# A change to a kernel

A Trainium2 kernel in raw Bass. Each change is traced through the code before it is run; then its result is given, and at the end why.

## The inputs

From the reference program:

~~~python
D_MODEL = 1024
BATCH = 1
SEQ = 256
DEPTH = 1
N_BRANCH = 4
BRANCH_W = D_MODEL // 4
HEAD_DIM = 64
POOL_WINDOWS = (2, 4, 8, 16)
POOL_GROUP = BRANCH_W // len(POOL_WINDOWS)
FOX_HEADS = BRANCH_W // HEAD_DIM
DSA_HEADS = BRANCH_W // HEAD_DIM
IDX_HEADS = 4
IDX_DIM = 64
DSA_TOPK = 256
CONV_W = 31
CONV_CH = BRANCH_W
N_GROUPS = 4
EXPERTS_PER_GROUP = 4
N_EXPERTS = N_GROUPS * EXPERTS_PER_GROUP
TOP_K_INNER = 2
D_FF_EXPERT = D_MODEL // 2
Q_BLOCK = 128
LN_EPS = 1e-5
NEG_INF = -1e30
DEEPNORM_ALPHA = (2.0 * DEPTH) ** 0.25
DEEPNORM_BETA = (8.0 * DEPTH) ** -0.25
SPLIT_SIZES = (
    BRANCH_W,
    FOX_HEADS * HEAD_DIM,
    FOX_HEADS * HEAD_DIM,
    FOX_HEADS * HEAD_DIM,
    FOX_HEADS,
    DSA_HEADS * HEAD_DIM,
    HEAD_DIM,
    HEAD_DIM,
    IDX_HEADS * IDX_DIM,
    IDX_DIM,
    IDX_HEADS,
    2 * CONV_CH,
    N_BRANCH * D_MODEL,
)
P_TOTAL = sum(SPLIT_SIZES)
kernel_name = "hybrid_pool_fox_dsa_conv_hmoe_deepnorm"
def setup_inputs(seed: int = 0) -> dict:
    key = jax.random.key(seed)
    ks = jax.random.split(key, 32)
    L, D = DEPTH, D_MODEL
    f32 = jnp.float32
    nrm = lambda k, shape, s: (jax.random.normal(k, shape, f32) * s)
    return {
        "x": nrm(ks[0], (BATCH, SEQ, D), 1.0),
        "ln_in_g": 1.0 + nrm(ks[1], (D,), 0.05),
        "ln_in_b": nrm(ks[2], (D,), 0.05),
        "w_in": nrm(ks[3], (L, D, P_TOTAL), D ** -0.5),
        "b_forget": 3.0 + nrm(ks[4], (L, FOX_HEADS), 0.5),
        "b_gate": nrm(ks[5], (L, N_BRANCH * D), 0.1),
        "pool_w": nrm(ks[6], (L, len(POOL_WINDOWS), POOL_GROUP, POOL_GROUP), POOL_GROUP ** -0.5),
        "pool_scale": 1.0 + nrm(ks[7], (L, BRANCH_W), 0.1),
        "conv_dw": nrm(ks[8], (L, CONV_W, CONV_CH), CONV_W ** -0.5),
        "conv_b": nrm(ks[9], (L, CONV_CH), 0.02),
        "conv_ln_g": 1.0 + nrm(ks[10], (L, CONV_CH), 0.05),
        "conv_ln_b": nrm(ks[11], (L, CONV_CH), 0.05),
        "w_branch": nrm(ks[12], (L, N_BRANCH, BRANCH_W, D), BRANCH_W ** -0.5),
        "w_out": nrm(ks[13], (L, D, D), D ** -0.5 * DEEPNORM_BETA),
        "ln1_g": 1.0 + nrm(ks[14], (L, D), 0.05),
        "ln1_b": nrm(ks[15], (L, D), 0.05),
        "router_g": nrm(ks[16], (L, D, N_GROUPS), D ** -0.5),
        "router_g_b": nrm(ks[17], (L, N_GROUPS), 0.01),
        "router_e": nrm(ks[18], (L, D, N_EXPERTS), D ** -0.5),
        "router_e_b": nrm(ks[19], (L, N_EXPERTS), 0.01),
        "expert_w_gate": nrm(ks[20], (L, N_EXPERTS, D, D_FF_EXPERT), D ** -0.5),
        "expert_w_up": nrm(ks[21], (L, N_EXPERTS, D, D_FF_EXPERT), D ** -0.5),
        "expert_w_down": nrm(ks[22], (L, N_EXPERTS, D_FF_EXPERT, D), D_FF_EXPERT ** -0.5 * DEEPNORM_BETA),
        "ln2_g": 1.0 + nrm(ks[23], (L, D), 0.05),
        "ln2_b": nrm(ks[24], (L, D), 0.05),
    }
def setup_inputs(seed=0):
    import zlib
    import numpy as np
    out = dict(_drawn_inputs(seed))
    spreads = {}
    factors = {'b_forget': 37.096,
     'b_gate': 3.403,
     'conv_b': 5.38,
     'conv_ln_g': 3.383,
     'conv_ln_b': 5.323,
     'router_g_b': 24.32,
     'router_e_b': 24.201}
    for name, (base, spread) in spreads.items():
        noise = np.random.default_rng([zlib.crc32(name.encode()), seed]).standard_normal(out[name].shape)
        drawn = base * np.exp(spread * noise) if base else spread * noise
        out[name] = __import__('jax').numpy.asarray(drawn.astype(out[name].dtype))
    for name, factor in factors.items():
        out[name] = (out[name] * factor).astype(out[name].dtype)
    return out
~~~

## The kernel

This version passes the check below. Parts that the changes do not touch are left out, as marked.

~~~python
import concourse.bass as bass
from concourse import mybir
from contextlib import ExitStack
def hybrid_trunk_kernel(nc: bass.Bass, a: dict, out: bass.AP):
    F32 = mybir.dt.float32
    I32 = mybir.dt.int32
    ALU = mybir.AluOpType
    ACT = mybir.ActivationFunctionType
    AX = mybir.AxisListType
    P = 128
    T, D = a["x"].shape[1], a["x"].shape[2]
    TB = T // P
    KC = D // P
    HALF = 512
    BW = D // 4
# ... lines 16 to 19 left out
    PADP = 16
    NB = 4
    NG = a["router_g"].shape[2]
    NE = a["router_e"].shape[2]
    EPG = NE // NG
# ... lines 25 to 30 stand in the diff
    TOPK = min(256, T // 4)
    ROUNDS = TOPK // 8
    NEG = -1e30
    TAKEN = -3e38
    EPS = 1e-5
    ALPHA = 2.0 ** 0.25
# ... lines 37 to 39 left out
    sizes = dict(pool=BW, fq=BW, fk=BW, fv=BW, ff=NH, dq=BW, dk=DH, dv=DH, iq=BW, ik=DH, iw=NH,
                 conv=2 * BW, gate=NB * D)
# ... lines 42 to 69 left out
    with ctx:
        def sb(name, shape, dt=F32):
            return ctx.enter_context(nc.sbuf_tensor(name, shape, dt))
        def sem(name):
            return ctx.enter_context(nc.semaphore(name))
        SLOTS = 6
        RING = 8
        with ExitStack() as rooms:
            rounded = [rooms.enter_context(nc.sbuf_tensor(f"rounded{i}", [P, KC * HALF], mybir.dt.float32r))
# ... lines 79 to 83 left out
        place = {0: 0, 1: KC * HALF, 2: 0, 3: 0}
        def early(part, shape, rows=P):
            n = 1
            for d in shape:
                n *= d
            at = place[part]
            place[part] += n
            assert place[part] <= (1 if part == 0 else 2) * KC * HALF
            v = (xflat if part == 3 else gflat)[0:rows, at:at + n]
            if len(shape) == 2:
                v = v.rearrange("p (a b) -> p a b", b=shape[1])
            if len(shape) == 3:
                v = v.rearrange("p (a b c) -> p a b c", b=shape[1], c=shape[2])
            return v
        hT = sb("hT", [P, KC, T])
        lnp = sb("lnp", [P, 2, D])
        hn = sb("hn", [P, TB, D])
        work = sb("work", [P, TB, D])
# ... lines 102 to 104 left out
        ident = sb("ident", [P, P])
        tri = sb("tri", [P, 3 * P])
        ln1p = sb("ln1p", [P, 2, D])
# ... lines 108 to 112 left out
        slot_no = sb("slot_no", [P, CAP])
# ... lines 114 to 129 left out
        glu = early(3, [2, T])
        hpad = early(3, [2, PADC + T])
        convy = early(3, [2, T])
        brT = early(3, [NB, 2, T])
        fs = sb("fs", [P, 6, TB, NH])
        lsb = early(0, [TB, NH, P])
        cq = sb("cq", [P, TB, NH])
        fbias0 = early(1, [NH, P])
        fbias1 = early(1, [NH, T])
        rel = early(0, [NH, T])
        score = [sb(f"score{b}", [P, (b + 1) * P]) for b in range(TB)]
        top8 = sb("top8", [P, 8])
        logit = [lflat[:, 2 * T:D].rearrange("p (h k) -> p h k", h=NH), early(3, [NH, T])]
        alibi = lflat[:, D:2 * D].rearrange("p (h k) -> p h k", h=NH)
        probT = early(3, [2, NH * P])
        tmp = probT
        smx = sb("smx", [P, 2, TB, 3, NH])
        stats = sb("stats", [P, TB, 2, 6])
# ... lines 148 to 166 stand in the diff
        bank = ctx.enter_context(nc.psum_tensor("bank", [P, 8, HALF], F32))
        def pair_bank(i):
            return bank[:, i:i + 2, :].rearrange("p a (j k) -> p (a j) k", j=2)
        s_x = [sem(f"x_loaded{t}") for t in range(TB)]
        s_vin = sem("ln_in_rows_loaded")
# ... lines 172 to 174 left out
        s_slot = [sem(f"slot{i}_loaded") for i in range(RING)]
        s_lnp = sem("ln_params_loaded")
# ... lines 177 to 235 left out
        s_mix = sem("branch_merged")
# ... lines 237 to 244 left out
        s_h1 = sem("layer1_output_ready")
        s_rtT = sem("router_logits_by_channel_in_psum")
        s_rtTo = sem("router_logits_by_channel_out")
        s_rt = sem("router_logits_in_psum")
        s_re = sem("router_exp_argument")
        s_rex = sem("router_exp_done")
        s_mask = sem("expert_mask_ready")
        s_rank = sem("ranks_in_psum")
# ... lines 253 to 264 stand in the diff
        m_u = sem("expert_up_in_psum")
        m_silu = sem("expert_silu_done")
        m_h = sem("expert_hidden_ready")
        m_hT = sem("expert_hidden_turned")
        m_hTo = sem("expert_hidden_turned_out")
        m_cT = sem("combine_turned")
# ... lines 271 to 281 stand in the diff
        s_shift = sem("last_mean_over_std_ready")
        s_zlast = sem("last_half_block_normalised")
        s_fin = sem("output_rows_ready")
        s_fin2 = sem("last_half_block_ready")
        s_out = sem("output_stored")
# ... lines 287 to 291 left out
        FIRST = [0] * RING
# ... lines 293 to 298 left out
        def slot(name, cols=HALF):
# ... lines 300 to 337 left out
        def _(sp):
            for t in range(TB):
                sp.dma_start(work[:, t, :], x_v[:, t, :]).then_inc(s_x[t], 16)
# ... lines 341 to 356 left out
            def load_bgate(t):
# ... lines 358 to 361 left out
                sp.dma_start(bgate[:, t % 2, :],
                             a["b_gate"][0][c:c + HALF].partition_broadcast(P)).then_inc(s_bg[t % 2], 16)
            for t in range(8):
# ... lines 365 to 367 left out
                sp.dma_start(slot(f"g{t}"), w_in[:, :, c:c + HALF]).then_inc(s_slot[SLOT[f"g{t}"]], 16)
# ... lines 369 to 382 left out
            sp.wait_ge(s_mix, 4 * NB)
            for e in range(RING - SLOTS):
# ... lines 385 to 391 left out
            def load_pairs(body, half, first):
                for n in range(first, BODY * 6):
                    pair, part = divmod(n, 6)
                    before, bpart = divmod(n - RING + BODY * 6, 6)
                    sp.wait_ge(PART_USED[bpart], body * BODY + before - BODY + 1)
                    load_part(sp, n % RING, half * BODY + pair, part)
            load_pairs(0, 0, RING)
            load_pairs(1, 1, 0)
            sp.wait_ge(s_np, 1)
            npass = sp.value_load(npass_i[0:1, 0:1], min_val=1, max_val=PASSES)
            with sp.If(npass > 1):
                with sp.Fori(1, npass) as again:
# ... lines 404 to 411 stand in the diff
            sp.dma_start(out_v[:, 1, 0:HALF], work[:, 1, 0:HALF]).then_inc(s_out, 16)
            sp.wait_ge(s_fin2, 1)
            sp.dma_start(out_v[:, 1, HALF:D], work[:, 1, HALF:D]).then_inc(s_out, 16)
            sp.wait_ge(s_out, 16 * 3)
        @block.gpsimd
        def _(pool):
            n = [0]
            def link(ins):
                n[0] += 1
                ins.then_inc(s_pch, 1)
                pool.wait_ge(s_pch, n[0])
            link(pool.memset(ident[:, :], 0.0))
            pool.affine_select(out=ident[:, :], in_=ident[:, :], compare_op=ALU.not_equal, fill=1.0, base=0,
# ... lines 425 to 444 left out
            def affine(t, dst, lnp, done):
                link(pool.tensor_tensor(dst[:, t, :], work[:, t, :], lnp[:, 0, :], ALU.mult))
                pool.tensor_tensor(dst[:, t, :], dst[:, t, :], lnp[:, 1, :], ALU.add).then_inc(done, 1)
# ... lines 448 to 450 left out
            pool.dma_start(rbias[:, 0:NG], a["router_g_b"][0].partition_broadcast(P)).then_inc(s_small, 16)
            pool.dma_start(rbias[:, NG:NG + NE], a["router_e_b"][0].partition_broadcast(P)).then_inc(s_small, 16)
# ... lines 453 to 455 left out
            pool.wait_ge(s_lnp, 32)
# ... lines 457 to 464 left out
            for name in ("s_val", "s_conv"):
                for q in range(4):
                    c = slice(q * QUARTER, (q + 1) * QUARTER)
                    pool.wait_ge(s_whi[name], q + 1)
                    pool.tensor_tensor(rounded[SLOT[name]][:, c], ring[:, SLOT[name], c],
                                       rounded[ROUNDED_AT[name]][:, c], ALU.subtract).then_inc(s_wlo[name], 1)
            def tile_rest(t):
                for q in range(4):
                    c = slice(q * QUARTER, (q + 1) * QUARTER)
                    pool.wait_ge(s_hi, 4 * t + q + 1)
                    pool.tensor_tensor(rounded[SLOT[f"g{t}"]][:, c], ring[:, SLOT[f"g{t}"], c],
                                       rounded[tile_part(t, 0)][:, c], ALU.subtract).then_inc(s_lo[1], 1)
            def gate_bias(t):
                dq, nb = divmod(t, NB)
                pool.wait_ge(s_bg[t % 2], 16 * (t // 2 + 1))
                pool.wait_ge(s_gout, 2 * (t + 1))
                g = gates[:, dq, :].rearrange("p (t n c) -> p t n c", t=TB, n=NB)[:, :, nb, :]
                pool.tensor_tensor(g, g, bgate[:, t % 2, :].unsqueeze(1).broadcast_to([P, TB, HALF]),
                                   ALU.add).then_inc(s_gbias, 1)
# ... lines 484 to 487 left out
            for q in range(4):
                c = slice(q * QUARTER, (q + 1) * QUARTER)
                pool.wait_ge(s_wbhi, q + 1)
                pool.tensor_tensor(rounded[SLOT["wb1"]][:, c], ring[:, SLOT["wb1"], c],
                                   rounded[WB_PART[1][0]][:, c], ALU.subtract).then_inc(s_wblo[1], 1)
            for j in range(2):
                for q in range(4):
                    c = slice(q * QUARTER, (q + 1) * QUARTER)
# ... lines 496 to 510 stand in the diff
            def root(t):
                nln[0] += 1
                act.wait_ge(s_var, nln[0])
                act.activation(mv[:, t, 3:4], mv[:, t, 2:3], ACT.Sqrt).then_inc(s_std, 1)
            def turned_rows(t, turned, bk, gain, bias, done, k0=0):
# ... lines 516 to 525 left out
            act.dma_start(bforget[:, :], a["b_forget"][0].partition_broadcast(P)).then_inc(s_bf, 16)
            act.dma_start(lnp[:, 0, :], a["ln_in_g"].partition_broadcast(P)).then_inc(s_lnp, 16)
            act.dma_start(lnp[:, 1, :], a["ln_in_b"].partition_broadcast(P)).then_inc(s_lnp, 16)
# ... lines 529 to 544 left out
            act.activation(iqT[:, :, :], u, ACT.Copy).then_inc(s_uout["iq"], 1)
# ... lines 546 to 552 left out
            act.activation(hT_part[0], hT[:, :, :], ACT.Copy).then_inc(s_hThi, 1)
# ... lines 554 to 563 left out
            act.activation(misc[:, :, :], u[:, :, 0:DH + 2 * NH], ACT.Copy).then_inc(s_uout["misc"], 1)
# ... lines 565 to 568 left out
            act.activation(dqT[:, :, :], u, ACT.Copy, scale=SCALE).then_inc(s_uout["dq"], 1)
# ... lines 570 to 584 left out
            act.activation(fqT[:, :, :], u, ACT.Copy, scale=SCALE).then_inc(s_uout["fq"], 1)
            u = unit("fk")
            act.activation(fkT[:, :, :], u, ACT.Copy).then_inc(s_uout["fk"], 1)
            unit_rounded("s_conv", 6)
            u = unit("fv")
            act.activation(fv[:, :, :], u, ACT.Copy).then_inc(s_uout["fv"], 1)
# ... lines 591 to 600 left out
            def turned(kc):
# ... lines 602 to 607 left out
                act.activation(probT[:, kc, :], bank[:, 6, :], ACT.Copy).then_inc(s_pTo, 1)
            def branch(i):
                act.wait_ge(s_pv, 2 * (i + 1))
                act.activation(brT[:, 1 + i], bank[:, 7, :].rearrange("p (j t) -> p j t", j=2),
                               ACT.Copy).then_inc(s_att, 1)
            def gate_out(t, b):
# ... lines 614 to 616 left out
                act.activation(g[:, b, nb, :], bank[:, b, :], ACT.Copy).then_inc(s_gout, 1)
# ... lines 618 to 620 left out
            act.activation(poolv[:, :, PADP:PADP + T], u, ACT.Copy).then_inc(s_uout["pool"], 1)
# ... lines 622 to 676 left out
            act.dma_start(ln1p[:, 0, :], a["ln1_g"][0].partition_broadcast(P)).then_inc(s_lnp, 16)
            act.dma_start(ln1p[:, 1, :], a["ln1_b"][0].partition_broadcast(P)).then_inc(s_lnp, 16)
# ... lines 679 to 693 left out
            def merged_rounded(i):
                act.wait_ge(s_mT, i + 1)
                act.activation(merged_part[0][:, 2 * i:2 * i + 2, :],
                               bank[:, 4 + i % 2, :].rearrange("p (c t) -> p c t", c=2), ACT.Copy)\
                    .then_inc(s_mTo, 1)
            def w_out_rounded(j, quarters):
                loaded(act, f"wo{j}")
                for q in quarters:
                    c = slice(q * QUARTER, (q + 1) * QUARTER)
                    act.activation(rounded[WO_PART[j][0]][:, c], ring[:, SLOT[f"wo{j}"], c], ACT.Copy)\
                        .then_inc(s_wohi, 1)
            act.wait_ge(s_up, 2 * NB)
# ... lines 706 to 708 left out
            act.wait_ge(s_up, 4 * NB)
            w_out_rounded(1, range(0, 2))
            merged_rounded(2)
            w_out_rounded(1, range(2, 4))
            merged_rounded(3)
            root(0)
            turned_rows(0, s_zT, 4, "ln1_g", "ln1_b", s_h1Ta)
# ... lines 716 to 736 stand in the diff
            act.activation(work[:, 1, HALF:D], acc[:, 1, HALF:D], ACT.Identity, bias=mv[:, 1, 5:6],
                           scale=mv[:, 1, 4:5]).then_inc(s_zlast, 1)
        @block.tensor
        def _(pe):
            def stay_warm(bk, n):
                for _ in range(n):
                    pe.transpose(bank[:, bk, 0:P], ident[:, :], ident[:, :])
# ... lines 744 to 746 left out
            pe.transpose(bank[:, 4, 0:NIN], vrows[0:NIN, :], ident[0:NIN, 0:NIN]).then_inc(s_vT, 1)
            def turn_rows(ready, bk, done):
                for t in range(TB):
                    pe.wait_ge(ready, t + 1)
                    for k in range(KC):
                        c = k % (KC // 2)
                        last = pe.transpose(bank[:, bk + 2 * t + k // (KC // 2), c * P:(c + 1) * P],
                                            work[:, t, k * P:(k + 1) * P], ident[:, :])
# ... lines 755 to 835 left out
            pe.transpose(bank[:, 7, 0:NROW], vrows[:, :], ident[0:NROW, 0:NROW]).then_inc(s_vT, 1)
# ... lines 837 to 958 left out
            def turn_merged(i):
                pe.wait_ge(s_mix, 8 * (i // 2 + 1))
# ... lines 961 to 970 left out
            def out_part(j, t, k0, k1):
                if k0 == 0:
                    pe.wait_ge(s_mix, 13 + 2 * t + j)
# ... lines 974 to 985 left out
            for dq in range(2):
                w = [rounded_slot(i) for i in WB_PART[dq]]
                for t in range(TB):
                    for n in range(NB):
                        if i < 2:
                            pe.wait_ge(s_gout, 16)
                        if t == 0:
                            pe.wait_ge(s_wblo[dq], n + 1)
                            pe.wait_ge(s_brlo, NB if n == 3 else NB - 1)
                        if i >= 4:
                            pe.wait_ge(s_mix, i - 3)
# ... lines 997 to 1016 left out
            for t in range(TB):
# ... lines 1018 to 1020 left out
                for k in range(KC):
                    last = pe.matmul(bank[0:NG + NE, t, 0:P], rw[:, k, :], hT[:, k, t * P:(t + 1) * P],
                                     start=(k == 0), stop=(k == KC - 1))
                last.then_inc(s_rtT, 1)
            for t in range(TB):
                pe.wait_ge(s_rtTo, t + 1)
                last = pe.transpose(bank[:, 2, t * 32:t * 32 + NG + NE], lgT[0:NG + NE, t * P:(t + 1) * P],
                                    ident[0:NG + NE, 0:NG + NE])
# ... lines 1029 to 1031 left out
            mask = rt[:, 12, :, :]
            o = bank[:, 1, 0:TB * NE]
            pe.matmul(o[:, 0:TB * NE], tri[:, P:2 * P], mask.rearrange("p t e -> p (t e)"),
                      start=True, stop=False)
            pe.matmul(o[:, NE:2 * NE], tri[:, 2 * P:3 * P], mask[:, 0, :], start=False, stop=True)\
                .then_inc(s_rank, 1)
# ... lines 1038 to 1116 stand in the diff
            def chain(ins):
                n[0] += 1
                ins.then_inc(s_dch, 1)
                return n[0]
            def link(ins):
                dve.wait_ge(s_dch, chain(ins))
            nln = [0]
            def half_stats(t, src, i):
                link(dve.bn_stats(stats[:, t, i, :], src))
            def row_var(t, parts):
                link(dve.bn_aggr(mv[:, t, 0:2], stats[:, t, 0:parts, :]))
                dve.tensor_scalar(mv[:, t, 2:3], mv[:, t, 1:2], EPS, None, ALU.add).then_inc(s_var, 1)
            def row_stats(t, src, width):
                parts = (width + HALF - 1) // HALF
                for i in range(parts):
                    w = width // parts
                    last = dve.bn_stats(stats[:, t, i, :], src[:, i * w:(i + 1) * w])
                link(last)
                row_var(t, parts)
# ... lines 1136 to 1144 left out
            for t in range(TB):
                inverse_std(t)
                normalise(t, work[:, t, :], work[:, t, :]).then_inc(s_z, 1)
# ... lines 1148 to 1162 left out
            dve.tensor_tensor(hT_part[1], hT[:, :, :], hT_part[0], ALU.subtract).then_inc(s_hTlo, 1)
# ... lines 1164 to 1176 left out
            dve.tensor_scalar(fs[:, 3], fs[:, 2], 1.0, None, ALU.add).then_inc(s_ls, 1)
# ... lines 1178 to 1199 left out
            def tile_rest(t):
                for q in range(4):
                    c = slice(q * QUARTER, (q + 1) * QUARTER)
                    dve.wait_ge(s_hi, 4 * t + q + 1)
                    dve.tensor_tensor(rounded[SLOT[f"g{t}"]][:, c], ring[:, SLOT[f"g{t}"], c],
                                      rounded[tile_part(t, 0)][:, c], ALU.subtract).then_inc(s_lo[0], 1)
# ... lines 1206 to 1208 left out
            dve.scalar_tensor_tensor(out=fs[:, 5], in0=fs[:, 0], scalar=0.0, in1=fs[:, 4],
                                     op0=ALU.min, op1=ALU.subtract).then_inc(s_lsb, 1)
# ... lines 1211 to 1223 left out
            dve.scalar_tensor_tensor(out=fbias1[:, :, :], in0=pair_bank(0), scalar=-1.0,
                                     in1=causal[:, :].unsqueeze(1).broadcast_to([P, NH, T]),
                                     op0=ALU.mult, op1=ALU.add).then_inc(s_cumo, 1)
# ... lines 1227 to 1287 left out
            dve.tensor_tensor(hpad[:, :, PADC:PADC + T], bank[:, 3, :].rearrange("p (c t) -> p c t", c=2),
                              glu[:, :, :], ALU.mult).then_inc(s_uout["conva"], 1)
# ... lines 1290 to 1337 left out
            for q in range(4):
                c = slice(q * QUARTER, (q + 1) * QUARTER)
                link(dve.tensor_copy(rounded[WB_PART[0][0]][:, c], ring[:, SLOT["wb0"], c]))
                dve.tensor_tensor(rounded[SLOT["wb0"]][:, c], ring[:, SLOT["wb0"], c],
                                  rounded[WB_PART[0][0]][:, c], ALU.subtract).then_inc(s_wblo[0], 1)
            dve.wait_ge(s_cbr, 1)
            split_branch(3)
            def merged_rest(i):
                dve.wait_ge(s_mTo, i + 1)
                c = slice(2 * i, 2 * i + 2)
                dve.tensor_tensor(merged_part[1][:, c, :],
                                  bank[:, 4 + i % 2, :].rearrange("p (c t) -> p c t", c=2),
                                  merged_part[0][:, c, :], ALU.subtract).then_inc(s_mTlo, 1)
            i = 0
            for dq in range(2):
                g = gates[:, dq, :].rearrange("p (t n c) -> p t n c", t=TB, n=NB)
                for t in range(TB):
# ... lines 1355 to 1357 left out
                    for nb in range(NB):
# ... lines 1359 to 1362 left out
                        if nb:
                            link(ins)
                            dve.tensor_tensor(o, o, tmp[:, nb % 2, :], ALU.add).then_inc(s_mix, 1)
                        else:
                            ins.then_inc(s_mix, 1)
                        i += 1
                        dve.wait_ge(s_mix, i)
# ... lines 1370 to 1381 left out
            for t in range(TB):
# ... lines 1383 to 1386 left out
                normalise(t, work[:, t, :], work[:, t, :]).then_inc(s_z1, 1)
            turned_rows(1, s_zT, 4, "ln1_g", "ln1_b", s_h1Td)
            for t in range(TB):
                dve.wait_ge(s_rtT, t + 1)
                dve.tensor_copy(lgT[0:NG + NE, t * P:(t + 1) * P], bank[0:NG + NE, t, 0:P]).then_inc(s_rtTo, 1)
            dve.wait_ge(s_rt, 1)
            R = [rt[:, i] for i in range(16)]
# ... lines 1394 to 1399 left out
            def first_max(v, val, hot, s):
# ... lines 1401 to 1404 left out
                link(dve.tensor_tensor(hot, s, rv[:, 2, :].unsqueeze(2).broadcast_to([P, rows, EPG]),
# ... lines 1406 to 1412 left out
            link(dve.scalar_tensor_tensor(out=v2, in0=hot1, scalar=TAKEN, in1=v1, op0=ALU.mult, op1=ALU.add))
            first_max(v2, rv[:, 1, :], hot2, s4)
            hotg4 = hot1.rearrange("p (t r) j -> p t r j", t=TB)[:, :, 0, :].unsqueeze(3)\
                .broadcast_to([P, TB, NG, EPG])
            link(dve.tensor_tensor(chosen, hot1, hot2, ALU.add))
            dve.tensor_tensor(R[12].rearrange("p t (g j) -> p t g j", g=NG), hotg4, by_group(chosen),
                              ALU.mult).then_inc(s_mask, 1)
            top = rv[:, :, :].rearrange("p i (t r) -> p i t r", t=TB)
            link(dve.tensor_tensor(R[7][:, :, 0:NG], lg[:, :, 0:NG],
                                   top[:, 0, :, 0:1].broadcast_to([P, TB, NG]), ALU.subtract))
            dve.tensor_tensor(R[7][:, :, NG:NG + NR], top[:, 1], top[:, 0], ALU.subtract).then_inc(s_re, 1)
# ... lines 1424 to 1440 stand in the diff
            dispatch(0)
            dve.wait_ge(s_rex, 1)
            e2 = R[8][:, :, NG + 1:NG + NR]
            link(dve.tensor_reduce(R[10][:, :, 0], R[8][:, :, 0:NG], AX.X, ALU.add))
            link(dve.tensor_scalar(R[10][:, :, 1:NR], e2, 1.0, None, ALU.add))
            link(dve.reciprocal(R[10][:, :, 0:NR], R[10][:, :, 0:NR]))
            link(dve.tensor_tensor(R[9][:, :, 0:NG], R[10][:, :, 1:NR],
                                   R[10][:, :, 0:1].broadcast_to([P, TB, NG]), ALU.mult))
            link(dve.tensor_tensor(R[9][:, :, NG:2 * NG], R[9][:, :, 0:NG], e2, ALU.mult))
            for hot, c in ((hot1, 0), (hot2, NG)):
                link(dve.tensor_tensor(by_group(hot), by_group(hot), R[9][:, :, c:c + NG].unsqueeze(3)
                                       .broadcast_to([P, TB, NG, EPG]), ALU.mult))
            link(dve.tensor_tensor(by_group(hot1), by_group(hot1), by_group(hot2), ALU.add))
            link(dve.tensor_tensor(R[13].rearrange("p t (g j) -> p t g j", g=NG), hotg4, by_group(hot1),
                                   ALU.mult))
            dve.memset(npass_f[:, 0:1], 1.0)
            dve.wait_ge(s_tot, 1)
            link(dve.tensor_reduce(npass_f[:, 6:7], bank[:, 7, 0:NE], AX.X, ALU.max))
            for q in range(1, PASSES):
                last = dve.tensor_scalar(npass_f[:, q:q + 1], npass_f[:, 6:7], CAP * q + 0.5, None, ALU.is_gt)
# ... lines 1461 to 1467 stand in the diff
                for t in range(TB):
# ... lines 1469 to 1528 stand in the diff
                .then_inc(s_shift, 1)
            scaled(0, slice(0, D))
            scaled(1, slice(0, HALF))
_INS = ["x", "ln_in_g", "ln_in_b", "w_in", "b_forget", "b_gate", "pool_w", "pool_scale", "conv_dw", "conv_b",
        "conv_ln_g", "conv_ln_b", "w_branch", "w_out", "ln1_g", "ln1_b", "router_g", "router_g_b",
        "router_e", "router_e_b", "expert_w_gate", "expert_w_up", "expert_w_down", "ln2_g", "ln2_b"]
# ... lines 1535 to 1551 left out
~~~

## The check

Each version is built for the chip and then run in the instruction-level simulator with its race detector on. The run must end, and the outputs must be finite and agree with the reference within bounds. A version can fail by a data race, a semaphore race, a deadlock, NaN or inf, wrong values, a read of memory that it has not written, or a refusal by the build. The simulator fills memory that was never written with NaN and refuses most reads of bytes that still belong to an earlier tile.

## Change 1, to the kernel above

~~~diff
--- before.py
+++ after.py
@@ -25,6 +25,7 @@
     DFF = a["expert_w_gate"].shape[3]
     FC = DFF // P
     PAIRS = NE // 2
+    GROUPS = NE // 4
     BODY = 4
     CAP = 64
     PASSES = T // CAP
@@ -148,19 +149,30 @@
         mv = sb("mv", [P, TB, 6])
         lgT = early(2, [T])
         lg = early(2, [TB, NG + NE])
-        xg = early(2, [KC, P])
+        xg = early(2, [KC, 2 * P])
         rt = early(2, [16, TB, NE])
         rq = early(2, [5, TB * (NG + NE)])
         rv = early(2, [3, TB * (NG + 1)])
-        rankp = early(2, [PASSES * PAIRS + 1, TB, 2])
-        wpair = early(2, [PASSES * PAIRS, TB, 2])
-        disp = early(2, [TB, 2, CAP])
-        dispw = early(2, [TB, 2, CAP])
-        comb = early(2, [TB * P])
+        rankp = early(2, [PASSES * GROUPS + 1, TB, 4])
+        wpair = early(2, [PASSES * PAIRS + 1, TB, 2])
+        wcur = early(2, [TB, 2])
+        wslot = early(2, [1])
         silu_g = early(2, [DFF])
+        assert place[2] <= KC * HALF
+        moe_r = rounded[RING + 1]
+        moe_at = [0]
+        def moe_rounded(n):
+            moe_at[0] += n
+            return moe_r[:, moe_at[0] - n:moe_at[0]]
+        disp = moe_rounded(TB * 4 * CAP).rearrange("p (t e s) -> p t e s", t=TB, e=4)
+        comb = moe_rounded(2 * TB * P).rearrange("p (i n) -> p i n", i=2)
+        yhi = moe_rounded(D)
+        ylo = moe_rounded(D)
+        place[2] = KC * HALF + moe_at[0]
         hexp = early(2, [DFF])
         hexT = early(2, [FC * P])
-        yexp = early(2, [D])
+        h1lo = rounded[RING + 2][:, 0:TB * D].rearrange("p (t n) -> p t n", t=TB)
+        h1hi = rounded[RING + 2][:, TB * D:2 * TB * D].rearrange("p (t n) -> p t n", t=TB)
         npass_f = sb("npass_f", [P, 8])
         npass_i = sb("npass_i", [P, 1], I32)
         acc = hn
@@ -253,12 +265,14 @@
         s_tot = sem("expert_totals_in_psum")
         s_tab = sem("tables_ready")
         s_np = sem("passes_known")
+        s_h1hi = sem("layer1_output_rounded")
+        s_h1lo = sem("layer1_output_rest_rounded")
+        m_zero = sem("first_merge_operands_cleared")
         m_disp = sem("dispatch_ready")
-        m_dispw = sem("weighted_dispatch_ready")
+        m_wcur = sem("pair_weights_copied")
         m_xg = sem("tokens_gathered")
         m_xga = sem("gathered_out_by_scalar")
         m_xgd = sem("gathered_out_by_vector")
-        m_xg0 = sem("tokens_gathered_first_chunks")
         m_g0 = sem("expert_gate_first_chunks_used")
         m_g = sem("expert_gate_in_psum")
         m_u0 = sem("expert_up_first_chunks_used")
@@ -271,11 +285,10 @@
         m_cTo = sem("combine_turned_out")
         m_y0 = sem("expert_output_first_half_in_psum")
         m_y = sem("expert_output_in_psum")
-        m_ya = sem("expert_output_out_by_scalar")
-        m_yd = sem("expert_output_out_by_vector")
+        m_yhi = sem("expert_output_rounded")
+        m_ylo = sem("expert_output_rest_rounded")
         m_c = sem("combined_in_psum")
         m_acc = sem("residual_sum_begun_or_added_to")
-        m_stat = sem("first_half_statistics_or_residual_begun")
         s_dch = sem("vector_chain")
         s_pch = sem("gpsimd_chain")
         s_ach = sem("scalar_chain")
@@ -404,8 +417,8 @@
                     for half in range(2):
                         load_pairs(sp.snap(again * 2 + half), half, 0)
             sp.wait_ge(s_h1, TB)
-            sp.dma_start(lnp[:, 0, :], a["ln2_g"][0].partition_broadcast(P)).then_inc(s_lnp, 16)
-            sp.dma_start(lnp[:, 1, :], a["ln2_b"][0].partition_broadcast(P)).then_inc(s_lnp, 16)
+            sp.dma_start(ln1p[:, 0, :], a["ln2_g"][0].partition_broadcast(P)).then_inc(s_lnp, 16)
+            sp.dma_start(ln1p[:, 1, :], a["ln2_b"][0].partition_broadcast(P)).then_inc(s_lnp, 16)
             sp.wait_ge(s_fin, 1)
             sp.dma_start(out_v[:, 0, :], work[:, 0, :]).then_inc(s_out, 16)
             sp.wait_ge(s_fin, 2)
@@ -496,15 +509,21 @@
                     pool.wait_ge(s_wohi, 4 * j + q + 1)
                     pool.tensor_tensor(rounded[SLOT[f"wo{j}"]][:, c], ring[:, SLOT[f"wo{j}"], c],
                                        rounded[WO_PART[j][0]][:, c], ALU.subtract).then_inc(s_wolo, 1)
+            pool.wait_ge(s_mix, 4 * NB)
+            pool.memset(moe_r[:, TB * 4 * CAP:moe_at[0]], 0.0).then_inc(m_zero, 1)
             pool.wait_ge(s_lnp, 64)
             for t in range(TB):
                 pool.wait_ge(s_zT, t + 1)
                 affine(t, work, ln1p, s_h1)
+            for t in range(TB):
+                pool.wait_ge(s_h1hi, t + 1)
+                pool.wait_ge(s_rtT, TB)
+                pool.tensor_tensor(h1lo[:, t, :], work[:, t, :], h1hi[:, t, :], ALU.subtract).then_inc(s_h1lo, 1)
             pool.wait_ge(s_lnp, 96)
             pool.wait_ge(s_zlast, 1)
             o = work[:, 1, HALF:D]
-            link(pool.tensor_tensor(o, o, lnp[:, 0, HALF:D], ALU.mult))
-            pool.tensor_tensor(o, o, lnp[:, 1, HALF:D], ALU.add).then_inc(s_fin2, 1)
+            link(pool.tensor_tensor(o, o, ln1p[:, 0, HALF:D], ALU.mult))
+            pool.tensor_tensor(o, o, ln1p[:, 1, HALF:D], ALU.add).then_inc(s_fin2, 1)
         @block.scalar
         def _(act):
             nln = [0]
@@ -716,21 +735,37 @@
             root(1)
             turned_rows(0, s_zT, 4, "ln1_g", "ln1_b", s_h1Ta, KC // 2)
             turned_rows(1, s_zT, 4, "ln1_g", "ln1_b", s_h1Ta)
+            for t in range(TB):
+                act.wait_ge(s_h1, t + 1)
+                act.activation(h1hi[:, t, :], work[:, t, :], ACT.Copy).then_inc(s_h1hi, 1)
             act.wait_ge(s_re, 1)
             act.activation(rt[:, 8, :, 0:2 * NG + 1], rt[:, 7, :, 0:2 * NG + 1], ACT.Exp).then_inc(s_rex, 1)
+            def gathered(b):
+                act.activation(xg[:, 2 * b:2 * b + 2, :].rearrange("p k s -> p (k s)"), bank[:, 2, :], ACT.Copy)\
+                    .then_inc(m_xga, 1)
+            for b in (0, 2):
+                act.wait_ge(m_xg, b + 1)
+                gathered(b)
             act.wait_ge(s_np, 1)
             npass = act.value_load(npass_i[0:1, 0:1], min_val=1, max_val=PASSES)
-            act.wait_ge(m_xg0, 1)
-            act.activation(xg[:, 0:KC // 2, :].rearrange("p k s -> p (k s)"), bank[:, 2, :], ACT.Copy)\
-                .then_inc(m_xga, 1)
-            with act.Fori(0, act.snap(npass * PAIRS)) as it:
-                act.wait_ge(m_g, it + 1)
-                act.activation(silu_g[:, :], bank[:, 0, :], ACT.Silu).then_inc(m_silu, 1)
-                act.wait_ge(m_xg0, it + 2)
-                act.activation(xg[:, 0:KC // 2, :].rearrange("p k s -> p (k s)"), bank[:, 2, :], ACT.Copy)\
-                    .then_inc(m_xga, 1)
-                act.wait_ge(m_y, it + 1)
-                act.activation(yexp[:, HALF:D], bank[:, 6, :], ACT.Copy).then_inc(m_ya, 1)
+            with act.Fori(0, act.snap(npass * (PAIRS // BODY))) as body:
+                for j in range(BODY):
+                    it = body * BODY + j
+                    group = body * (BODY // 2) + j // 2
+                    act.wait_ge(m_g, it + 1)
+                    act.activation(silu_g[:, :], bank[:, 0, :], ACT.Silu).then_inc(m_silu, 1)
+                    act.wait_ge(m_hT, it + 1)
+                    act.activation(hexT[:, :], bank[:, 4, :], ACT.Copy).then_inc(m_hTo, 1)
+                    if j % 2:
+                        act.wait_ge(m_xg, group * 4 + 5)
+                        gathered(0)
+                    act.wait_ge(m_y0, it + 1)
+                    act.activation(yhi[:, 0:HALF], bank[:, 5, :], ACT.Copy).then_inc(m_yhi, 1)
+                    if j % 2:
+                        act.wait_ge(m_xg, group * 4 + 7)
+                        gathered(2)
+                    act.wait_ge(m_y, it + 1)
+                    act.activation(yhi[:, HALF:D], bank[:, 6, :], ACT.Copy).then_inc(m_yhi, 1)
             root(0)
             root(1)
             act.wait_ge(s_shift, 1)
@@ -1038,79 +1073,100 @@
             pe.matmul(bank[:, 7, 0:NE], tri[:, 2 * P:3 * P], mask[:, 0, :], start=True, stop=False)
             pe.matmul(bank[:, 7, 0:NE], tri[:, 2 * P:3 * P], mask[:, 1, :], start=False, stop=True)\
                 .then_inc(s_tot, 1)
-            def gather(chunks):
-                for k in chunks:
+            def gather(b):
+                for k in (2 * b, 2 * b + 1):
                     for t in range(TB):
-                        last = pe.matmul(bank[:, 2 + k // 4, (k % 4) * P:(k % 4 + 1) * P],
-                                         work[:, t, k * P:(k + 1) * P],
-                                         disp[:, t].rearrange("p e s -> p (e s)"),
-                                         start=(t == 0), stop=(t == TB - 1))
-                    if k == KC // 2 - 1:
-                        last.then_inc(m_xg0, 1)
-                    if k == KC - 1:
-                        last.then_inc(m_xg, 1)
+                        for part in (h1hi, h1lo):
+                            last = pe.matmul(bank[:, 2 + b % 2, (k % 2) * 2 * P:(k % 2 + 1) * 2 * P],
+                                             part[:, t, k * P:(k + 1) * P],
+                                             disp[:, t].rearrange("p e s -> p (e s)"),
+                                             start=(t == 0 and part is h1hi), stop=(t == TB - 1 and part is h1lo))
+                last.then_inc(m_xg, 1)
+            MERGED_IN = (5, 6, 0, 7)
+            def merge(before, half):
+                for t in range(TB):
+                    for part in (yhi, ylo):
+                        last = pe.matmul(bank[:, MERGED_IN[2 * half + t], :], comb[:, before % 2, t * P:(t + 1) * P],
+                                         part[:, half * HALF:(half + 1) * HALF], start=(part is yhi),
+                                         stop=(part is ylo))
+                    last.then_inc(m_c, 1)
             pe.wait_ge(m_disp, 1)
-            pe.wait_ge(s_h1, TB)
-            gather(range(KC))
+            pe.wait_ge(s_h1hi, TB)
+            pe.wait_ge(s_h1lo, TB)
+            gather(0)
+            gather(1)
+            pe.wait_ge(m_xga, 1)
+            gather(2)
+            pe.wait_ge(m_xgd, 1)
+            gather(3)
+            pe.wait_ge(m_zero, 1)
             pe.wait_ge(s_np, 1)
             npass = pe.value_load(npass_i[0:1, 0:1], min_val=1, max_val=PASSES)
             with pe.Fori(0, pe.snap(npass * (PAIRS // BODY))) as body:
                 for j in range(BODY):
                     it = body * BODY + j
+                    group = body * (BODY // 2) + j // 2
                     def weights(part):
                         load = 6 * j + part
                         s = load % RING
                         each = BODY * 6 // RING
                         pe.wait_ge(s_slot[s], body * (32 * each) + FIRST[s] + 32 * (load // RING + 1))
                         return expert_slot(s)
-                    pe.wait_ge(m_xga, it + 1)
+                    own = disp[:, :, 2 * (j % 2):2 * (j % 2) + 2, :].bitcast(F32)
+                    pe.wait_ge(m_acc, it * 4 + 2)
+                    pe.wait_ge(m_wcur, it + 1)
+                    for t in range(TB):
+                        pe.transpose(bank[:, 7, t * P:(t + 1) * P], own[:, t].rearrange("p e s -> p (e s)"),
+                                     ident[:, :])
+                    for t in range(TB):
+                        last = pe.matmul(bank[:, 7, TB * P:TB * P + 2], own[:, t].rearrange("p e s -> p (e s)"),
+                                         wcur[:, t, :], start=(t == 0), stop=(t == TB - 1))
+                    last.then_inc(m_cT, 1)
                     for part in range(4):
-                        if part == 1:
-                            pe.wait_ge(m_xgd, it + 1)
+                        if part < 2:
+                            pe.wait_ge(m_xga, group * 2 + 1 + part)
+                            pe.wait_ge(m_xgd, group * 2 + 1 + part)
                         h = part % 2
                         w = weights(part)
                         for k in range(FC):
                             for e in range(2):
+                                c = P * (j % 2) + CAP * e
                                 last = pe.matmul(bank[CAP * e:CAP * e + CAP, part // 2, :],
-                                                 xg[:, FC * h + k, CAP * e:CAP * e + CAP], w[:, e, k, :],
+                                                 xg[:, FC * h + k, c:c + CAP], w[:, e, k, :],
                                                  start=(h == 0 and k == 0), stop=(h == 1 and k == FC - 1))
                         last.then_inc(PART_USED[part], 1)
-                    pe.wait_ge(m_dispw, it + 1)
-                    pe.wait_ge(m_acc, it * 4 + 1)
-                    for t in range(TB):
-                        last = pe.transpose(bank[:, 7, t * P:(t + 1) * P],
-                                            dispw[:, t].rearrange("p e s -> p (e s)"), ident[:, :])
-                    last.then_inc(m_cT, 1)
-                    pe.wait_ge(m_disp, it + 2)
-                    gather(range(0, 2))
+                    pe.wait_ge(m_silu, it + 1)
+                    pe.wait_ge(m_cTo, it + 1)
+                    for half in range(2):
+                        pe.wait_ge(m_ylo, it * 2)
+                        merge(j + 1, half)
                     pe.wait_ge(m_h, it + 1)
                     for f in range(FC):
                         last = pe.transpose(bank[:, 4, f * P:(f + 1) * P], hexp[:, f * P:(f + 1) * P],
                                             ident[:, :])
                     last.then_inc(m_hT, 1)
-                    gather(range(2, 4))
+                    if j % 2:
+                        pe.wait_ge(m_disp, group + 2)
+                        gather(0)
+                        gather(1)
                     pe.wait_ge(m_hTo, it + 1)
                     for half in range(2):
                         w = weights(4 + half)
+                        pe.wait_ge(m_acc, it * 4 + 3 + half)
                         for f in range(FC):
                             for e in range(2):
                                 last = pe.matmul(bank[CAP * e:CAP * e + CAP, 5 + half, :],
                                                  hexT[:, f * P + CAP * e:f * P + CAP * e + CAP],
                                                  w[:, e, f, :], start=(f == 0), stop=(f == FC - 1))
                         last.then_inc(PART_USED[4 + half], 1)
-                        gather(range(4 + 2 * half, 6 + 2 * half))
-                        if half == 0:
-                            pe.wait_ge(m_cTo, it + 1)
-                            pe.wait_ge(m_yd, it + 1)
-                        else:
-                            pe.wait_ge(m_ya, it + 1)
-                        for t in range(TB):
-                            i = 2 * half + t
-                            if i >= 2:
-                                pe.wait_ge(m_acc, it * 4 + i)
-                            pe.matmul(bank[:, 7 if i % 2 == 0 else 4, :], comb[:, t * P:(t + 1) * P],
-                                      yexp[:, half * HALF:(half + 1) * HALF], start=True, stop=True)\
-                                .then_inc(m_c, 1)
+                        if j % 2:
+                            pe.wait_ge((m_xga, m_xgd)[half], group * 2 + 3)
+                            gather(2 + half)
+            pairs = pe.snap(npass * PAIRS)
+            pe.wait_ge(m_acc, pairs * 4 + 2)
+            for half in range(2):
+                pe.wait_ge(m_ylo, pairs * 2 - 1 + half)
+                merge(BODY + 1, half)
         @block.vector
         def _(dve):
             n = [0]
@@ -1424,17 +1480,20 @@
             dve.wait_ge(s_rank, 1)
             ranks = bank[:, 1, 0:2 * NE].rearrange("p (t e) -> p t e", t=TB)
             link(dve.tensor_tensor(R[14], ranks, R[12], ALU.mult))
-            slots = slot_no[:, :].unsqueeze(1).broadcast_to([P, 2, CAP])
-            def dispatch(it):
+            slots = slot_no[:, :].unsqueeze(1).broadcast_to([P, 4, CAP])
+            def dispatch(group):
                 for t in range(TB):
-                    r = rankp[:, bass.ds(it, 1), t, :].rearrange("p o e -> p (o e)")
-                    last = dve.tensor_tensor(disp[:, t], slots, r.unsqueeze(2).broadcast_to([P, 2, CAP]),
+                    r = rankp[:, bass.ds(group, 1), t, :].rearrange("p o e -> p (o e)")
+                    last = dve.tensor_tensor(disp[:, t], slots, r.unsqueeze(2).broadcast_to([P, 4, CAP]),
                                              ALU.is_equal)
                 last.then_inc(m_disp, 1)
+            def pair_weights(it):
+                dve.tensor_copy(wcur[:, :, :], wpair[:, bass.ds(it, 1), :, :].rearrange("p o t e -> p (o t) e"))\
+                    .then_inc(m_wcur, 1)
             def pass_ranks(q):
                 for t in range(TB):
-                    last = dve.tensor_scalar(rankp[:, q * PAIRS:(q + 1) * PAIRS, t, :],
-                                             R[14][:, t].rearrange("p (i e) -> p i e", e=2),
+                    last = dve.tensor_scalar(rankp[:, q * GROUPS:(q + 1) * GROUPS, t, :],
+                                             R[14][:, t].rearrange("p (i e) -> p i e", e=4),
                                              -1.0 - CAP * q, None, ALU.add)
                 return last
             link(pass_ranks(0))
@@ -1461,7 +1520,8 @@
             link(last)
             link(dve.tensor_reduce(npass_f[:, PASSES:PASSES + 1], npass_f[:, 0:PASSES], AX.X, ALU.add))
             dve.tensor_copy(npass_i[:, :], npass_f[:, PASSES:PASSES + 1]).then_inc(s_np, 1)
-            dve.memset(rankp[:, PASSES * PAIRS], -1.0)
+            dve.memset(rankp[:, PASSES * GROUPS], -1.0)
+            dve.memset(wpair[:, PASSES * PAIRS], 0.0)
             for q in range(PASSES):
                 if q:
                     pass_ranks(q)
@@ -1469,60 +1529,72 @@
                     last = dve.tensor_copy(wpair[:, q * PAIRS:(q + 1) * PAIRS, t, :],
                                            R[13][:, t].rearrange("p (i e) -> p i e", e=2))
             link(last)
+            def gathered(b):
+                dve.tensor_copy(xg[:, 2 * b:2 * b + 2, :].rearrange("p k s -> p (k s)"), bank[:, 3, :])\
+                    .then_inc(m_xgd, 1)
+            pair_weights(0)
+            for b in (1, 3):
+                dve.wait_ge(m_xg, b + 1)
+                gathered(b)
             dve.wait_ge(s_h1, TB)
             for t in range(TB):
-                dve.tensor_scalar(acc[:, t, :], work[:, t, :], ALPHA, None, ALU.mult)\
-                    .then_inc((m_stat, m_acc)[t], 1)
-            def gathered():
-                dve.tensor_copy(xg[:, KC // 2:KC, :].rearrange("p k s -> p (k s)"), bank[:, 3, :])\
-                    .then_inc(m_xgd, 1)
-            dve.wait_ge(m_xg, 1)
-            gathered()
+                dve.tensor_scalar(acc[:, t, :], work[:, t, :], ALPHA, None, ALU.mult).then_inc(m_acc, 1)
+            def merged(i):
+                half, t = divmod(i, 2)
+                o = acc[:, t, half * HALF:(half + 1) * HALF]
+                return dve.tensor_tensor(o, o, bank[:, (5, 6, 0, 7)[i], :], ALU.add)
             dve.wait_ge(s_np, 1)
             npass = dve.value_load(npass_i[0:1, 0:1], min_val=1, max_val=PASSES)
-            with dve.Fori(0, dve.snap(npass * PAIRS)) as it:
-                dve.wait_ge(m_disp, it + 1)
-                for t in range(TB):
-                    w = wpair[:, bass.ds(it, 1), t, :].rearrange("p o e -> p (o e)")
-                    last = dve.tensor_tensor(dispw[:, t], disp[:, t],
-                                             w.unsqueeze(2).broadcast_to([P, 2, CAP]), ALU.mult)
-                last.then_inc(m_dispw, 1)
-                dve.wait_ge(m_dispw, it + 1)
-                dve.wait_ge(m_xg, it + 1)
-                dispatch(it + 1)
-                dve.wait_ge(m_u, it + 1)
-                dve.wait_ge(m_silu, it + 1)
-                dve.tensor_tensor(hexp[:, :], silu_g[:, :], bank[:, 1, :], ALU.mult).then_inc(m_h, 1)
-                dve.wait_ge(m_cT, it + 1)
-                dve.tensor_copy(comb[:, :], bank[:, 7, 0:TB * P]).then_inc(m_cTo, 1)
-                dve.wait_ge(m_hT, it + 1)
-                dve.tensor_copy(hexT[:, :], bank[:, 4, :]).then_inc(m_hTo, 1)
-                dve.wait_ge(m_y0, it + 1)
-                dve.tensor_copy(yexp[:, 0:HALF], bank[:, 5, :]).then_inc(m_yd, 1)
-                dve.wait_ge(m_acc, it * 4 + 1)
-                for i in range(4):
-                    half, t = divmod(i, 2)
-                    if i == 2:
-                        dve.wait_ge(m_xg, it + 2)
-                        gathered()
-                    dve.wait_ge(m_c, it * 4 + i + 1)
-                    o = acc[:, t, half * HALF:(half + 1) * HALF]
-                    dve.tensor_tensor(o, o, bank[:, 7 if i % 2 == 0 else 4, :], ALU.add).then_inc(m_acc, 1)
-                    if half == 0:
-                        dve.wait_ge(m_acc, it * 4 + i + 2)
-                        dve.wait_ge(m_stat, it * 2 + i + 1)
-                        dve.bn_stats(stats[:, t, 0, :], o).then_inc(m_stat, 1)
-            dve.wait_ge(m_acc, dve.snap(npass * (4 * PAIRS) + 1))
+            with dve.Fori(0, dve.snap(npass * (PAIRS // BODY))) as body:
+                for j in range(BODY):
+                    it = body * BODY + j
+                    group = body * (BODY // 2) + j // 2
+                    dve.wait_ge(m_cT, it + 1)
+                    dve.tensor_copy(comb[:, j % 2, :], bank[:, 7, 0:TB * P])
+                    dve.tensor_copy(wslot[0:CAP, :], bank[0:CAP, 7, TB * P:TB * P + 1])
+                    dve.tensor_copy(wslot[CAP:P, :], bank[CAP:P, 7, TB * P + 1:TB * P + 2]).then_inc(m_cTo, 1)
+                    if j % 2:
+                        dispatch(group + 1)
+                    dve.wait_ge(m_cTo, it + 1)
+                    dve.wait_ge(m_u, it + 1)
+                    dve.wait_ge(m_silu, it + 1)
+                    dve.scalar_tensor_tensor(out=hexp[:, :], in0=silu_g[:, :], scalar=wslot[:, 0:1],
+                                             in1=bank[:, 1, :], op0=ALU.mult, op1=ALU.mult).then_inc(m_h, 1)
+                    dve.wait_ge(m_acc, it * 4 + 2)
+                    for i in range(4):
+                        dve.wait_ge(m_c, it * 4 + i + 1)
+                        merged(i).then_inc(m_acc, 1)
+                    dve.wait_ge(m_wcur, it + 1)
+                    if j % 2:
+                        dve.wait_ge(m_xg, group * 4 + 6)
+                        gathered(1)
+                    if j < BODY - 1:
+                        pair_weights(it + 1)
+                    for half in range(2):
+                        dve.wait_ge(m_yhi, it * 2 + half + 1)
+                        c = slice(half * HALF, (half + 1) * HALF)
+                        dve.tensor_tensor(ylo[:, c], bank[:, 5 + half, :], yhi[:, c], ALU.subtract)\
+                            .then_inc(m_ylo, 1)
+                    if j % 2:
+                        dve.wait_ge(m_xg, group * 4 + 8)
+                        gathered(3)
+                    if j == BODY - 1:
+                        pair_weights(it + 1)
+            pairs = dve.snap(npass * PAIRS)
+            dve.wait_ge(m_acc, pairs * 4 + 2)
             dve.wait_ge(s_lnp, 96)
-            dve.wait_ge(m_stat, dve.snap(npass * (2 * PAIRS) + 1))
-            for t in range(TB):
-                half_stats(t, acc[:, t, HALF:D], 1)
-                row_var(t, 2)
+            for i in range(4):
+                half, t = divmod(i, 2)
+                dve.wait_ge(m_c, pairs * 4 + i + 1)
+                link(merged(i))
+                half_stats(t, acc[:, t, half * HALF:(half + 1) * HALF], half)
+                if half:
+                    row_var(t, 2)
             def scaled(t, c):
                 link(dve.scalar_tensor_tensor(out=work[:, t, c], in0=acc[:, t, c], scalar=mv[:, t, 0:1],
-                                              in1=lnp[:, 0, c], op0=ALU.subtract, op1=ALU.mult))
+                                              in1=ln1p[:, 0, c], op0=ALU.subtract, op1=ALU.mult))
                 dve.scalar_tensor_tensor(out=work[:, t, c], in0=work[:, t, c], scalar=mv[:, t, 4:5],
-                                         in1=lnp[:, 1, c], op0=ALU.mult, op1=ALU.add).then_inc(s_fin, 1)
+                                         in1=ln1p[:, 1, c], op0=ALU.mult, op1=ALU.add).then_inc(s_fin, 1)
             inverse_std(0)
             inverse_std(1)
             dve.tensor_scalar(mv[:, 1, 5:6], mv[:, 1, 0:1], mv[:, 1, 4:5], -1.0, ALU.mult, ALU.mult)\
~~~

### Trace

1. The hunks, in order.
 - Constants: `GROUPS = NE // 4`.
 - Layout: `xg` becomes [8, 256]. `rankp`/`wpair` are resized, and `wcur`/`wslot` are new. `disp`, `comb`, `yhi`, `ylo` move into `rounded[RING + 1]`, and `h1hi`/`h1lo` into `rounded[RING + 2]`. `dispw` and `yexp` go.
 - Semaphores: `s_h1hi`, `s_h1lo`, `m_zero`, `m_wcur`, `m_yhi`, `m_ylo` in; `m_dispw`, `m_xg0`, `m_ya`, `m_yd`, `m_stat` out.
 - SP: the ln2 rows now land in `ln1p`.
 - GpSimd: memset of `moe_r[:, 512:3072]`, then `h1lo`.
 - ScalarE: `h1hi`; bank 2 to `xg`; loop over banks 0, 4, 5, 6.
 - TensorE: `gather(b)` into banks 2/3; `merge` into banks 5, 6, 0, 7, one pair late; a final merge after the loop.
 - VectorE (three hunks): dispatch by group, `pair_weights`, the memsets of `rankp` and `wpair`, then the loop with `merged`, `ylo`, `gathered`, and a tail with statistics.

2. Space. NE=16, T=256, TB=2, KC=8, PASSES=4. Part 2 before the assert: 256+40+2048+512+200+30+136+132+4+1+512 = 3871, at most 4096. The rounded part is 512+512+1024+1024 = 3072. Then place is 7168, plus `hexp` 512 and `hexT` 512 = 8192, exactly the limit `2 * KC * HALF`. `h1lo` and `h1hi` take 2048 each of 4096. All fits.

3. Are the old contents free? The memset waits for `s_mix` 16, and the merge makes 2*2*4 = 16 increments, so the `gates` readers are done. `h1hi` is written after ScalarE's `turned_rows(1, ...)`, which follows the transposes of row block 1. `h1lo` also waits `s_rtT` 2. The aliases of `rounded[RING + 2]` are in left-out lines; nothing printed contradicts the reuse.

4. First merge: `merge(1, half)` at it=0 reads `comb[:, 1]`, `yhi`, `ylo`. The memset covers columns 512 to 3071, which is all three, and `pe.wait_ge(m_zero, 1)` precedes it. `comb[:, 0]` is written only after `m_cT`, which follows that wait. Zeros are merged, harmlessly.

5. Gather counts. Before the loop `m_xg`=4, `m_xga`=2, `m_xgd`=2. For group 0 at j=1, ScalarE waits 5 and 7 and VectorE 6 and 8: the increments of gather(0), (2), (1), (3). `gather(2)` waits `m_xga` 3 and `gather(3)` waits `m_xgd` 3, so bank 2 or 3 is drained before being rewritten. At group 1, parts 0 and 1 wait 3 and 4 on both. `xg` is overwritten only after gathers that follow parts 0-3 on TensorE; the Trainium skill's TensorE page says MATMULs start and complete in program order. Closed.

6. `disp` and weights. `dispatch(group + 1)` follows `m_cT`, which marks the last transpose and weight matmul reading `disp`. The largest index is 16, and `rankp[:, 16]` is set to -1. `wpair[:, 32]` is zeroed. `wcur` is rewritten after VectorE's `m_cT` wait. `wslot` is filled from columns 256 and 257 of bank 7 and waited through `m_cTo` before `hexp` uses it. One input of the `hexp` operation is in PSUM, which is legal.

7. Is there a cycle at j=1? TensorE: transposes, parts, merge, hexp transposes, gather 0/1, y0, gather 2, y1, gather 3. ScalarE: silu, hexT, gathered(0), yhi0, gathered(2), yhi1. VectorE: comb, dispatch, hexp, merged, gathered(1), ylo0, ylo1, gathered(3). Each wait is met by an item whose own predecessors come earlier; `gather(3)` needs gathered(1), which stands before ylo0. No cycle.

8. PSUM banks inside the loop. At the start of it=n, `m_acc` >= 4n+2 means all four merges of n-1 are read, freeing banks 0 and 7. Merge at n waits `m_silu` n+1 (bank 0), `m_cTo` n+1 (bank 7) and `m_ylo` 2n. At n=3 that is 6, meaning both halves of pairs 0, 1 and 2, so banks 5 and 6 are both drained. y0 waits 4n+3 (bank 5 merged) and y1 4n+4 (bank 6 merged). All close, because the in-loop `m_ylo` value does not depend on `half`.

9. Is the final merge as careful? Its lines are `pe.wait_ge(m_ylo, pairs * 2 - 1 + half)` then `merge(BODY + 1, half)`. With npass=1, pairs=8: half 0 waits for 15, half 1 for 16. `MERGED_IN = (5, 6, 0, 7)` is indexed by `2 * half + t`, so half 0 writes bank 5 for t=0 and bank 6 for t=1.
 `m_ylo` = 15 marks only `ylo[:, 0:512]` of pair 7, computed from bank 5. Bank 6 holds y1 of pair 7. Its readers are ScalarE's `act.activation(yhi[:, HALF:D], bank[:, 6, :], ...)` (`m_yhi` 16) and VectorE's subtraction from `bank[:, 5 + half, :]` at half=1 (`m_ylo` 16).

10. Does another wait order those reads before the bank 6 write? `pe.wait_ge(m_acc, 34)`: increment 34 is `merged(3)` of it=7, which VectorE issues before ylo0. The last in-loop wait, `gather(3)` on `m_xgd` 9 (group 3: 2*3+3), is gathered(1), also before ylo0. `m_xga` 9 is gathered(0), before yhi0. `m_ylo` 15 implies `m_yhi` 15, which is yhi0 alone. Neither read of bank 6 has to be complete. y1's matmuls, all of `gather(3)` and the t=0 merge stand between, but they only take time.

11. Consequence. TensorE may write `bank[:, 6, :]`, with `start=(part is yhi)`, while ScalarE or VectorE still reads it. The same bytes are touched on every partition. The Trainium skill's PSUM page says a TensorE write beside another engine's read in one bank and quadrant is a collision which the hardware does not arbitrate, so the bank needs a semaphore guard. `npass` does not alter this: for npass=2 the wait is 31 of 32.

12. Remaining places. Tail: VectorE waits `m_c` 33 to 36, and the final merge gives 32+4. `link` separates each sum from its statistics. `ln1p` is reloaded after `s_h1` 2, when both affines are done. hi+lo operands in float32r keep the value close, and scaling the hidden row by the slot weight commutes with the down projection. Nothing earlier fails on the printed lines.

13. Weighing. The only fault found is the unordered bank 6 write of `merge(BODY + 1, 0)` at t=1 against the last `yhi`/`ylo` half. It exists for every `npass`, and a race detector that follows semaphore order should report it even if timing keeps the values right. The forecast is a data race on PSUM, with a small chance that the detector sees only overlap in time and the gathers hide it.

Verdict before the run: it fails with a data race (chance of passing: 13 in 100).

### Result

The version was refused by the build.

~~~text
AssertionError: memset: ap has dtype dt.float32r, which MEMSET cannot write (the compiler back end fails NEFF generation with NCC_IXCG864, an ISA check); memset a float32 bitcast of the access pattern instead, ap.bitcast(dt.float32), which fills it with the constant's float32 bits (a float32r matmul truncates the low 12 mantissa bits of whatever the tile holds)
  line 1621, in kernel: hybrid_trunk_kernel(nc, aps, out)
  line 429, in hybrid_trunk_kernel: @block.gpsimd
  line 513, in _: pool.memset(moe_r[:, TB * 4 * CAP:moe_at[0]], 0.0).then_inc(m_zero, 1)
~~~

## Trying a fix

The message says that MEMSET cannot write an access pattern of dtype `float32r`, and it names GpSimd's memset of `moe_r[:, TB * 4 * CAP:moe_at[0]]`. `moe_r = rounded[RING + 1]`, and the `rounded` tensors are declared `mybir.dt.float32r`, so columns 512 to 3071 carry that dtype. The change added this line to clear `comb`, `yhi` and `ylo` for the first merge. The repair has to keep the clearing: a float32 bitcast fills the same bytes with zero, and rounding leaves zero alone. The other printed memsets have no float32r output that shows. The build stopped before the fault of steps 9 to 11 could act, so the same patch makes both halves of the final merge wait for `m_ylo` at `pairs * 2`, which covers both readers of bank 6.

~~~diff
--- before.py
+++ after.py
@@ -511,5 +511,5 @@
                                        rounded[WO_PART[j][0]][:, c], ALU.subtract).then_inc(s_wolo, 1)
             pool.wait_ge(s_mix, 4 * NB)
-            pool.memset(moe_r[:, TB * 4 * CAP:moe_at[0]], 0.0).then_inc(m_zero, 1)
+            pool.memset(moe_r[:, TB * 4 * CAP:moe_at[0]].bitcast(F32), 0.0).then_inc(m_zero, 1)
             pool.wait_ge(s_lnp, 64)
             for t in range(TB):
@@ -1166,5 +1166,5 @@
             pe.wait_ge(m_acc, pairs * 4 + 2)
             for half in range(2):
-                pe.wait_ge(m_ylo, pairs * 2 - 1 + half)
+                pe.wait_ge(m_ylo, pairs * 2)
                 merge(BODY + 1, half)
         @block.vector
~~~

The memset now writes float32 zeros over the same 2560 columns, and `m_zero` still orders them before the first merge. `m_ylo` reaches `pairs * 2` without any help from the final merge, so the stronger wait cannot deadlock, and it follows the last `yhi` and `ylo` reads of bank 6. Space does not change. The remaining risk is a hidden fault: another dtype refusal on the float32r views, or an alias of `rounded[RING + 2]` in left-out lines. A pass is somewhat likelier than not. Chance of passing: 66 in 100.

The patched version passed the check.

The run confirms that the build accepts the float32 bitcast and that the patched version meets the check; it was not run on a chip. The bitcast cures the refusal. No run had the old `m_ylo` wait without the refused memset, so the need for the second edit rests on the code. The second edit gives up starting the t=0 merge into bank 5 at `m_ylo` 15; waiting for 16 only before the t=1 merge would keep that overlap.

## Why change 1 failed

The deciding rule comes from the message: MEMSET takes no float32r output, so a memset that clears such storage has to write through a view that is not float32r, such as a float32 bitcast of the same bytes. Before the change nothing of this kind was needed: `comb` and `yexp` were filled in the same iteration in which the merge read them, so no first merge needed cleared operands.

A second rule, which played no part in the refusal, is the guard on PSUM: a TensorE write must not overlap another engine's access to the same bank and quadrant, and it has to come after the reads of what it replaces. Before the change the merge wrote only banks 7 and 4, never the output banks 5 and 6.

On a chip. The build refuses this version, so no program exists and nothing reaches a chip.

The trace in hindsight. Steps 3 and 4 visited the memset but tested only when it runs and which columns it covers. They assumed that its operand was legal for the instruction. The printed allocation of `rounded` with `mybir.dt.float32r`, followed through `moe_r`, shows the dtype. The same diff writes `.bitcast(F32)` on `own`, a cue that the dtype of this storage matters. Step 12's "Nothing earlier fails on the printed lines" was false. The forecast of step 13 and the verdict named a data race as the failure, but the check reported a build refusal.

The bank 6 race of steps 9 to 11 is a separate fault, and no run tested it, because the build stopped first. The printed waits bear it out: `m_ylo` 15 does not cover the `yhi` and `ylo` reads of bank 6 for the last pair. In the patched version both halves wait for 16 at eight pairs, and VectorE makes that increment only after its own read and after `m_yhi` 16, which marks ScalarE's.

To carry over. When a change adds a memset on a view carved out of a float32r tensor, trace the view back to its allocation and check the dtype that MEMSET receives before checking order or coverage.
